# A change to a kernel

A Trainium2 kernel in raw Bass. Each change is traced through the code before it is run; then its result is given, and at the end why.

## The inputs

From the reference program:

~~~python
D_MODEL = 1024
BATCH = 1
SEQ = 256
DEPTH = 2
NSA_HEADS = 8
NSA_KV_GROUPS = 2
NSA_HPG = NSA_HEADS // NSA_KV_GROUPS
NSA_HEAD_DIM = 64
CMP_LEN = 32
CMP_STRIDE = 16
SLC_BLOCK = 64
N_SELECT = 16
WINDOW = 512
Q_BLOCK = 128
FORCE_SCORE = 1.0e4
RET_HEADS = 8
RET_QK_DIM = 64
RET_V_DIM = 128
RET_CHUNK = 128
ROPE_BASE = 10000.0
REL_BUCKETS = 32
REL_MAX_EXACT = 16
REL_MAX_DIST = 2048
N_EXPERTS = 16
N_GROUPS = 4
EXPERTS_PER_GROUP = N_EXPERTS // N_GROUPS
TOP_K = 2
D_EXPERT = 512
MOE_BLOCK = 128
DN_ALPHA = (2 * DEPTH) ** 0.25
DN_BETA = (8 * DEPTH) ** -0.25
LN_EPS = 1e-5
GN_EPS = 1e-5
NEG_INF = -1e30
W_NSA_Q = NSA_HEADS * NSA_HEAD_DIM
W_NSA_KV = NSA_KV_GROUPS * NSA_HEAD_DIM
W_NSA_GATE = NSA_HEADS * 3
W_RET_QK = RET_HEADS * RET_QK_DIM
W_RET_V = RET_HEADS * RET_V_DIM
IN_WIDTHS = (W_NSA_Q, W_NSA_KV, W_NSA_KV, W_NSA_KV, W_NSA_KV, W_NSA_KV, W_NSA_KV, W_NSA_GATE,
             W_RET_QK, W_RET_QK, W_RET_V, W_RET_V, D_MODEL, D_MODEL)
def setup_inputs(seed: int = 0) -> dict:
    key = jax.random.key(seed)
    ks = jax.random.split(key, 18)
    def nrm(k, shape, scale):
        return jax.random.normal(k, shape, jnp.float32) * scale
    return {
        'x': nrm(ks[0], (BATCH, SEQ, D_MODEL), 1.0),
        'w_in': nrm(ks[1], (DEPTH, D_MODEL, D_IN), D_MODEL ** -0.5),
        'cmp_pos': nrm(ks[2], (DEPTH, 2, CMP_LEN, NSA_HEAD_DIM), 0.1),
        'cmp_w1': nrm(ks[3], (DEPTH, 2, CMP_LEN * NSA_HEAD_DIM, NSA_HEAD_DIM), (CMP_LEN * NSA_HEAD_DIM) ** -0.5),
        'cmp_w2': nrm(ks[4], (DEPTH, 2, NSA_HEAD_DIM, NSA_HEAD_DIM), NSA_HEAD_DIM ** -0.5),
        'w_br_a': nrm(ks[5], (DEPTH, W_NSA_Q, D_MODEL), W_NSA_Q ** -0.5),
        'w_br_b': nrm(ks[6], (DEPTH, W_RET_V, D_MODEL), W_RET_V ** -0.5),
        'w_o': nrm(ks[7], (DEPTH, D_MODEL, D_MODEL), D_MODEL ** -0.5 * DN_BETA),
        'ln1_g': 1.0 + nrm(ks[8], (DEPTH, D_MODEL), 0.02),
        'ln1_b': nrm(ks[9], (DEPTH, D_MODEL), 0.02),
        'w_router': nrm(ks[10], (D_MODEL, N_EXPERTS), D_MODEL ** -0.5),
        'router_bias': nrm(ks[11], (N_EXPERTS,), 0.01),
        'moe_w_gate': nrm(ks[12], (DEPTH, N_EXPERTS, D_MODEL, D_EXPERT), D_MODEL ** -0.5),
        'moe_w_up': nrm(ks[13], (DEPTH, N_EXPERTS, D_MODEL, D_EXPERT), D_MODEL ** -0.5),
        'moe_w_down': nrm(ks[14], (DEPTH, N_EXPERTS, D_EXPERT, D_MODEL), D_EXPERT ** -0.5 * DN_BETA),
        'ln2_g': 1.0 + nrm(ks[15], (DEPTH, D_MODEL), 0.02),
        'ln2_b': nrm(ks[16], (DEPTH, D_MODEL), 0.02),
        'rel_bias': nrm(ks[17], (REL_BUCKETS, NSA_HEADS), 0.2),
    }
def setup_inputs(seed=0):
    import zlib
    import numpy as np
    out = dict(_drawn_inputs(seed))
    spreads = {}
    factors = {'rel_bias': 3.436}
    for name, (base, spread) in spreads.items():
        noise = np.random.default_rng([zlib.crc32(name.encode()), seed]).standard_normal(out[name].shape)
        drawn = base * np.exp(spread * noise) if base else spread * noise
        out[name] = __import__('jax').numpy.asarray(drawn.astype(out[name].dtype))
    for name, factor in factors.items():
        out[name] = (out[name] * factor).astype(out[name].dtype)
    return out
~~~

## The kernel

This version passes the check below. Parts that the changes do not touch are left out, as marked.

~~~python
import concourse.bass as bass
from concourse import mybir
from contextlib import ExitStack
F32 = mybir.dt.float32
F32R = mybir.dt.float32r
ALU = mybir.AluOpType
ACT = mybir.ActivationFunctionType
AX = mybir.AxisListType
P = 128
D = 1024
SEQ = 256
DEPTH = 2
NT = SEQ // P
KD = D // P
NH = 8
HD = 64
GROUPS = 2
HPG = NH // GROUPS
NSTRIDE, NLEN = 16, 32
NC = (SEQ - NLEN) // NSTRIDE + 1
CP = 16
L2 = NLEN // 2
NE = 16
EG = 4
FE = 512
NG3 = 3 * NH
ALPHA = float((2 * DEPTH) ** 0.25)
LN_EPS = 1e-5
MASKED = -1e30
SLOT = KD * 512
RING = 8
O_Q, O_KC, O_KW = 0, 512, 1024
O_QR, O_KR, O_VR, O_GR, O_MA, O_MB = 1304, 1816, 2328, 3352, 4376, 5400
ROW = 6424
CHUNKS = [("in", O_Q, 512), ("in", O_KC, 512), ("in", O_KW, 280), ("in", O_QR, 512), ("in", O_KR, 512),
          ("in", O_VR, 512), ("in", O_VR + 512, 512), ("in", O_GR, 512), ("in", O_GR + 512, 512),
          ("in", O_MA, 512), ("in", O_MA + 512, 512), ("br_a", 0, 1024),
          ("in", O_MB, 512), ("in", O_MB + 512, 512), ("br_b", 0, 512), ("br_b", 512, 512),
          ("o", 0, 512), ("o", 512, 512)]
NCH = len(CHUNKS)
MRAW = 4
EXPERT_SLOT = (2, 3, 0, 1, 4, 5, 6, 7)
SLOTS = 64
PAIRS = NE // 2
STEPS = [("xT", t, c) for t in range(NT) for c in range(2)]
# ... lines 46 to 49 left out
for _h in range(NH):
    STEPS += [("T", _h)] + ([("S", _h + 2)] if _h < NH - 2 else []) + [_side[_h]]
    if _h < 2:
        STEPS += [("rot", _h + 2)]
    STEPS += [("V", _h)] + ([("N", _h + 2)] if _h < NH - 2 else [])
STEPS += [_side[8], ("ST", 0)]
_side = [("ma", i) for i in range(4)] + [("wa", i) for i in range(4)]
for _h in range(NH):
    STEPS += [_side[_h]] + ([("ST", _h + 1)] if _h < NH - 1 else []) + [("Y", _h)]
STEPS += [("GN",)] + [("mb", i) for i in range(4)]
STEPS += [("ybT", t, c) for t in range(NT) for c in range(2)]
# ... lines 61 to 66 left out
LAST = {0: ("q", 1), 1: ("ksvs",), 2: ("gate",), 3: ("qr", 1), 4: ("kr", 1), 5: ("vr", 0, 1), 6: ("vr", 1, 1),
# ... lines 68 to 71 left out
SPLIT_AFTER = {0: (("xT", 0, 1), ("xT", 0, 1)), 1: (("xT", 1, 1), ("q", 0)), 2: (("q", 1), ("kcvc",)), 3: (("ksvs",), ("kwvw",)),
# ... lines 73 to 81 left out
SOFT_AT = {s: i for i, s in enumerate([s for s in STEPS if s[0] in ("S", "CS", "route")])}
EXP_AT = {s: i for i, s in enumerate([s for s in STEPS if s[0] in ("N", "CN", "route")])}
CHUNK_OF = {"q": 0, "kcvc": 1, "ksvs": 1, "kwvw": 2, "gate": 2, "qr": 3, "kr": 4}
PJ = [s for s in STEPS if s[0] in ("q", "kcvc", "ksvs", "kwvw", "gate", "qr", "kr", "vr", "gr", "ma", "mb", "H", "KC")]
TP, SC, PV = [], [], []
# ... lines 87 to 92 left out
        SC.append(_s)
    if _s[0] == "S":
        SC += [_s + (0,), _s + (1,)]
    if _s[0] == "Y" or (_s[0] == "V" and _s[1] % 2):
        PV.append(_s)
PJ_AT = {s: i for i, s in enumerate(PJ)}
TP_AT = {s: i for i, s in enumerate(TP)}
SC_AT = {s: i for i, s in enumerate(SC)}
PV_AT = {s: i for i, s in enumerate(PV)}
LO_AT = {s: i for i, s in enumerate([s for s in TP if s[0] in ("xT", "ybT")])}
C_ID, C_SWAP, C_COS, C_SIN, C_CADD, C_CMUL, C_BLK, C_EIDX, C_GIDX = 0, 128, 256, 512, 768, 800, 832, 840, 856
C_TRI, C_ONES, C_IOTA = 860, 988, 1116
NCONST = 1180
FWD, FWD0, REV = 528, 272, 384
class Signal:
    def __init__(self, sem, per_layer, credit=0):
        self.sem, self.per_layer, self.credit = sem, per_layer, credit
    def at(self, l, n):
        return l * self.per_layer + n + self.credit
    def after(self, n):
        return n + self.credit
def build(nc, t):
    with ExitStack() as ctx:
        def sb(name, *shape):
            return ctx.enter_context(nc.sbuf_tensor(name, [P, *shape], F32))
        def sb_both(name, *shape):
            tensor = sb(name, *shape)
            size = 4
            for n in shape:
                size *= n
            return tensor, nc.alloc_sbuf_tensor_at(name + "_r", [P, *shape], F32R, offset=nc.sbuf_base - size)
        def bank(name):
            return ctx.enter_context(nc.psum_tensor(name, [P, 512], F32))
        def sem(name, per_layer=0, credit=0):
            return Signal(ctx.enter_context(nc.semaphore(name)), per_layer, credit)
        ring, ring_r = zip(*[sb_both(f"slot{i}", SLOT) for i in range(RING)])
        def blocks(a, slot_, half, width=SEQ):
            return a[slot_][:, half * KD * SEQ:(half + 1) * KD * SEQ].rearrange("p (k s) -> p k s", s=width)
        xT, xT_r = blocks(ring, 6, 0), blocks(ring_r, 6, 0)
        xhi_r = blocks(ring_r, 6, 1)
        ybT, ybT_r = blocks(ring, 7, 0), blocks(ring_r, 7, 0)
        bias = blocks(ring, 7, 1)
        x = sb("x", NT, D)
        merged, merged_r = sb_both("merged", KD, SEQ)
        qz = merged
        qrz = ybT
        lnw, lnw_r = sb_both("lnw", 2, D)
        krT = lnw[:, 0, :].rearrange("p (b s) -> p b s", s=SEQ)
        yaT = lnw[:, 1, :].rearrange("p (b s) -> p b s", s=SEQ)
        vr = sb("vr", NT, D)
        gateb = vr[:].rearrange("p t d -> p (t d)").rearrange("p (b s) -> p b s", s=SEQ)
        yb = sb("yb", NT, D)
        yraw = sb("yraw", NT, D)
        decay = bias
        kTd, kTd_r = sb_both("kTd", GROUPS, 2, SEQ)
        vn = sb("vn", NT, 2, P)
        sbuf_s = sb("scores", 768)
        pT = sb("pT", 768)
        const = sb("const", NCONST)
        wrt = sb("wrt", KD, NE)
        bcmp = sb("bcmp", NT, NH, CP)
        scmp = sb("scmp", NT * NH, CP)
        pcT = sb("pcT", SEQ)
        vcz = sb("vcz", NH, HD)
        kcd = sb("kcd", GROUPS, CP)
        gk = sb("gk", GROUPS, NC)
        gv = sb("gv", GROUPS, HPG, CP)
        gates = sb("gates", NT, NG3)
        w2 = sb("w2", HD)
        pos = sb("pos", 2, L2)
        small = sb("small", 512)
        cmpw = vr[:].rearrange("p a d -> p (a d)").rearrange("p (v l m) -> p v l m", v=2, l=L2)
        yflat = yraw[:].rearrange("p t d -> p (t d)")
        kv2 = yflat[:, 0:1024].rearrange("p (v g s) -> p v g s", v=2, g=GROUPS)
# ... lines 167 to 189 left out
        acc = merged[:].rearrange("p k s -> p (k s)").rearrange("p (t d) -> p t d", t=NT)
        key = sb("key", NT, NE + 2)
        wpad = sb("wpad", NT, NE + 2)
        passes_sb = ctx.enter_context(nc.sbuf_tensor("passes", [P, 1], mybir.dt.int32))
        for name, rows_, o, n in (("s_rel4", P, 0, 4 * NH), ("s_rev", 32, 40, REV), ("s_fwd", P, 440, FWD),
                                  ("s_neg", NH, 1000, REV), ("s_rows", NH, 1400, REV)):
            t[name] = ybf[0:rows_, o:o + n]
        t["s_rb"] = sb("router_bias_rows", NE)[:]
        ident = const[:, C_ID:C_ID + P]
        cosT = const[:, C_COS:C_COS + SEQ]
        sinT = const[:, C_SIN:C_SIN + SEQ]
        at = [0]
        def piece(n):
            at[0] += n
            return small[:, at[0] - n:at[0]]
        nmax, psum4, r4 = piece(4), piece(4), piece(4)
        cmax, csum, crec = piece(16), piece(16), piece(16)
# ... lines 207 to 210 left out
        lmv = piece(4).rearrange("p (t n) -> p t n", t=NT)
        rt = sb("rt", 12, NT, NE)
        npf = sb("passes_float", 4)
        pj = [bank(f"pj{i}") for i in range(2)]
# ... lines 215 to 234 left out
        disp_made, disp_ready, key_moved = sem("disp_made"), sem("disp_ready"), sem("key_moved")
        xg_ready, xg_done = sem("xg_ready", 0, 2), sem("xg_done")
        g_ready, u_ready, silu_done, h_ready = sem("g_ready"), sem("u_ready"), sem("silu_done"), sem("h_ready")
        dt_ready, dt_done = sem("dt_ready", 0, 1), sem("dt_done", 0, 1)
        ht_ready, ht_done = sem("ht_ready"), sem("ht_done", 0, 1)
        y_ready, y_done = sem("y_ready"), sem("y_done", 0, 2)
        c_ready, acc_done = sem("c_ready"), sem("acc_done", 0, 4)
        dve_step, sp_paced, pe_paced, dve_paced = sem("dve_step"), sem("sp_paced"), sem("pe_paced"), sem("dve_paced")
        out_done = sem("out_done")
        rows_dram = nc.dram_tensor("bias_rows", [NH, REV], F32)
        PITCH = REV + P
        SHIFTED = PITCH * P + P
        shift_dram = nc.dram_tensor("bias_shifted", [NH, SHIFTED], F32)
        shift_out = sem("shift_out")
        def w_in(l, o, n):
            return t["w_in"][l].rearrange("(k p) n -> p k n", p=P)[:, :, o:o + n]
        def chunk_source(l, n):
            kind, o, width = CHUNKS[n]
            if kind == "in":
                return w_in(l, o, width), KD * width
            if kind == "br_a":
                return t["w_br_a"][l].rearrange("(k p) n -> p k n", p=P), 4 * D
            name = "w_br_b" if kind == "br_b" else "w_o"
            return t[name][l].rearrange("(k p) n -> p k n", p=P)[:, :, o:o + width], KD * width
        def slot(i, k, width, ring=ring):
            return ring[i][:, 0:k * width].rearrange("p (k n) -> p k n", k=k)
        def chunk_parts(n):
            k, width = (4, D) if CHUNKS[n][0] == "br_a" else (KD, CHUNKS[n][2])
            return slot(MRAW + n % 2, k, width, ring_r), slot(n % MRAW, k, width, ring_r)
        def weights_in(eng, l, n):
            eng.wait_ge(split_done.sem, split_done.at(l, 2 * n + 2))
        def wait_chunk_used(eng, l, n):
            if LAST[n] in PJ_AT:
                eng.wait_ge(pj_ready.sem, pj_ready.at(l, PJ_AT[LAST[n]] + 1))
            else:
                eng.wait_ge(sc_ready.sem, sc_ready.at(l, SC_AT[LAST[n]] + 1))
        block = ctx.enter_context(nc.Block())
        @block.sync
        def _(sp):
            def load(n, dst_floats, src, k, width):
                dst = slot(n % MRAW, k, width)
                for a in (0, 64):
                    sp.dma_start(dst[a:a + 64], src[a:a + 64]).then_inc(landed[n % MRAW].sem, 16)
            def load_expert(l, i, pair, u, odd):
                src = t[("moe_w_gate", "moe_w_up", "moe_w_down")[i]][l].rearrange("e a b -> (e a) b")
                rows, width = (D, FE) if i < 2 else (FE, D)
                src = src[bass.ds((pair * 2 + u) * rows, rows), :].rearrange("(k p) n -> p k n", p=P)
                j = 6 + u if i == 0 and odd else 2 * i + u
                dst = slot(EXPERT_SLOT[j], rows // P, width)
                for a in (0, 64):
                    sp.dma_start(dst[a:a + 64], src[a:a + 64]).then_inc(landed_e[j].sem, 16)
            def load_gate(l, pair, g, odd):
                sp.wait_ge(g_ready.sem, g_ready.after(g - 1))
                sp.sem_inc(sp_paced.sem, 1)
                for u in range(2):
                    load_expert(l, 0, pair, u, odd)
            def load_up_down(l, pair, g, odd):
                for i, freed in ((1, u_ready), (2, y_ready)):
                    sp.wait_ge(freed.sem, freed.after(g * i))
                    sp.sem_inc(sp_paced.sem, 1)
                    for u in range(2):
                        load_expert(l, i, pair, u, odd)
            def load_rest(l, g0):
                with sp.Fori(0, PAIRS // 2 - 1) as two:
                    for odd in range(2):
                        pair = sp.snap(two * 2 + 2 + odd)
                        load_gate(l, pair, sp.snap(g0 + pair), odd)
                        load_up_down(l, sp.snap(pair - 1), sp.snap(g0 + pair - 1), 1 - odd)
                load_up_down(l, PAIRS - 1, g0 + (PAIRS - 1), 1)
            pairs_before = 0
            for l in range(DEPTH):
                for n in range(NCH):
                    if n >= MRAW:
                        wait_chunk_used(sp, l, n - MRAW)
                    elif l > 0 and n % 2 == 0:
                        freed = (u_ready, g_ready)[n // 2]
                        sp.wait_ge(freed.sem, freed.after(pairs_before))
                        sp.sem_inc(sp_paced.sem, 1)
                    if l == 0 and n == 0:
                        for tile in range(NT):
                            sp.dma_start(x[:, tile, :], t["x"][0, tile * P:(tile + 1) * P, :]).then_inc(x_in.sem, 16)
                    src, floats = chunk_source(l, n)
                    load(n, floats, src, *((4, D) if CHUNKS[n][0] == "br_a" else (KD, CHUNKS[n][2])))
                for u in range(2):
                    wait_chunk_used(sp, l, NCH - 4 + u)
                    load_expert(l, 0, 0, u, 0)
                sp.wait_ge(sc_ready.sem, sc_ready.at(l, SC_AT[("wb", 3)] + 1))
                load_expert(l, 0, 1, 1, 1)
                for i in (1, 2):
                    for u in range(2):
                        wait_chunk_used(sp, l, NCH - 2 + u)
                        load_expert(l, i, 0, u, 0)
                sp.wait_ge(sc_ready.sem, sc_ready.at(l, SC_AT[("R", NT - 1)] + 1))
                load_expert(l, 0, 1, 0, 1)
                load_rest(l, pairs_before)
                sp.wait_ge(passes_ready.sem, passes_ready.at(l, 1))
                passes = sp.value_load(passes_sb[0:1, 0:1], min_val=1, max_val=SEQ // SLOTS)
                with sp.If(passes > 1):
                    with sp.Fori(1, passes) as r:
                        g0 = sp.snap(pairs_before + r * PAIRS)
                        load_gate(l, 0, g0, 0)
                        load_gate(l, 1, sp.snap(g0 + 1), 1)
                        load_up_down(l, 0, g0, 0)
                        load_rest(l, g0)
                pairs_before = sp.snap(pairs_before + passes * PAIRS)
            for tile in range(NT):
                sp.wait_ge(x_ready.sem, x_ready.at(DEPTH - 1, 3 + tile))
                sp.dma_start(t["out"][0, tile * P:(tile + 1) * P, :], x[:, tile, :]).then_inc(out_done.sem, 16)
            sp.wait_ge(out_done.sem, 32)
        @block.gpsimd
        def _(pool):
            def zero_halves(l, buf, n):
                for i, (rows, first) in enumerate(((slice(64, P), 0), (slice(0, 64), 1))):
                    pool.memset(buf[rows, first:NH:2, :], 0.0).then_inc(zeroed.sem, 1)
                    pool.wait_ge(zeroed.sem, zeroed.at(l, n + i + 1))
            def load_bias():
                pool.dma_start(bias, bass.AP(shift_dram, P - 1, [[PITCH, P], [SHIFTED, NH], [1, SEQ]])).then_inc(toep_in.sem, 16)
            pool.memset(t["s_rel4"], 0.0).then_inc(zero_once.sem, 1)
            pool.memset(kcd[:], 0.0).then_inc(zero_once.sem, 1)
            pool.memset(gv[:], 0.0).then_inc(zero_once.sem, 1)
            pool.wait_ge(zero_once.sem, 1)
            for j in range(4):
                pool.dma_start(t["s_rel4"][32 * j:32 * j + 32, NH * j:NH * j + NH], t["rel_bias"]).then_inc(rel_in.sem, 16)
            pool.wait_ge(zero_once.sem, 3)
            for l in range(DEPTH):
                if l == 0:
                    zero_halves(l, qz, 0)
                    pool.wait_ge(setup_rows.sem, 1)
                    pool.dma_start(rows_dram[:, :], t["s_rows"]).then_inc(rows_out.sem, 16)
                    zero_halves(l, qrz, 2)
                    pool.wait_ge(rows_out.sem, 16)
                    pool.dma_start(bass.AP(shift_dram, 0, [[PITCH + 1, P], [SHIFTED, NH], [1, REV]]),
                                   bass.AP(rows_dram, 0, [[0, P], [REV, NH], [1, REV]])).then_inc(shift_out.sem, 16)
                    pool.wait_ge(shift_out.sem, 16)
                    load_bias()
                else:
                    pool.wait_ge(x_ready.sem, x_ready.at(l - 1, 4))
                    zero_halves(l, qz, 0)
                    load_bias()
                for v in range(2):
                    pool.dma_start(cmpw[:, v], t["cmp_w1"][l, v].rearrange("(l q) m -> q l m", q=P)).then_inc(cw_in.sem, 16)
                    pool.dma_start(w2[64 * v:64 * v + 64, :], t["cmp_w2"][l, v]).then_inc(cw_in.sem, 16)
                    pool.dma_start(pos[:, v, :], t["cmp_pos"][l, v]).then_inc(cw_in.sem, 16)
                if l == 0:
                    pool.dma_start(wrt[:], t["w_router"].rearrange("(k p) e -> p k e", p=P)).then_inc(router_in.sem, 16)
                    pool.dma_start(t["s_rb"], t["router_bias"].rearrange("(a e) -> a e", a=1).broadcast_to([P, NE])).then_inc(router_in.sem, 16)
                else:
                    zero_halves(l, qrz, 2)
                pool.wait_ge(sc_done.sem, sc_done.at(l, SC_AT[("S", NH - 1, NT - 1)] + 1))
                pool.dma_start(decay, t["c_decay"]).then_inc(decay_in.sem, 16)
                pool.wait_ge(sc_ready.sem, sc_ready.at(l, SC_AT[("wa", 3)] + 1))
                for i, name in enumerate(("ln1_g", "ln1_b")):
                    pool.dma_start(lnw[:, i, :], t[name][l:l + 1, :].broadcast_to([P, D])).then_inc(lnw_in.sem, 16)
                pool.wait_ge(x_ready.sem, x_ready.at(l, 2))
                for i, name in enumerate(("ln2_g", "ln2_b")):
                    pool.dma_start(lnw[:, i, :], t[name][l:l + 1, :].broadcast_to([P, D])).then_inc(lnw_in.sem, 16)
        @block.tensor
        def _(pe):
# ... lines 393 to 395 left out
            def take(banks, done, index, l, step):
                i = index[step]
                pe.wait_ge(done.sem, done.at(l, max(i - 1, 0)))
                if index is TP_AT and i >= 2 and TP[i - 2] in LO_AT:
                    pe.wait_ge(lo_done.sem, lo_done.at(l, LO_AT[TP[i - 2]] + 1))
                return banks[i % 2]
            def split_product(out, stationary, moving, nk):
                for k in range(nk):
                    for n, (a, b) in enumerate(((0, 0), (0, 1), (1, 0))):
                        ins = mm(out, stationary(a, k), moving(b, k), start=(k == 0 and n == 0), stop=(k == nk - 1 and n == 2))
                return ins
            def columns(out, chunk, col, parts=x_parts, nk=KD):
                w = chunk_parts(chunk)
                return split_product(out, lambda a, k: w[a][:, k, col:col + P], lambda b, k: parts[b][:, k, :], nk)
            def rows(tile, out, chunk, col, width, parts=x_parts):
                w = chunk_parts(chunk)
                return split_product(out, lambda a, k: parts[a][:, k, tile * P:(tile + 1) * P],
                                     lambda b, k: w[b][:, k, col:col + width], KD)
            def bias_products():
                pe.wait_ge(rel_in.sem, 64)
                pe.wait_ge(setup_in.sem, 48)
                mm(sc[0][0:NH, 0:REV], t["s_rel4"][0:32, 0:NH], t["s_rev"], start=True, stop=True).then_inc(setup_mm.sem, 1)
                for qt in range(NT):
                    for c in range(0, CP, 4):
                        o = FWD0 + qt * P - NSTRIDE * c - (NLEN - 1)
                        ins = mm(sc[1][:, (qt * CP + c) * NH:(qt * CP + c + 4) * NH], t["s_fwd"][:, o:o + P], t["s_rel4"],
                                 start=True, stop=True)
                ins.then_inc(setup_mm.sem, 1)
            pairs_before = gathers_before = 0
            for l in range(DEPTH):
                for step in STEPS:
                    kind = step[0]
                    if kind in ("xT", "x1T", "ybT"):
                        _, tile, c = step
                        if c == 0:
# ... lines 431 to 434 left out
                            elif l == 0:
                                pe.wait_ge(consts_in.sem, 16)
                                pe.wait_ge(x_in.sem, 32)
                            else:
                                pe.wait_ge(x_ready.sem, x_ready.at(l - 1, 3 + tile))
                        src = yb if kind == "ybT" else x
                        b = take(tp, tp_done, TP_AT, l, step)
                        for i in range(4):
# ... lines 443 to 521 left out
                    elif kind == "rot":
                        i = step[1]
                        src = ("qr", "kr")[i // 2], i % 2
                        pe.wait_ge(pj_done.sem, pj_done.at(l, PJ_AT[src] + 1))
                        b = take(sc, sc_done, SC_AT, l, step)
                        mm(b[:], const[:, C_SWAP:C_SWAP + P], rraw[:, i % 2].rearrange("p b s -> p (b s)"),
# ... lines 528 to 620 left out
                    elif kind == "K":
# ... lines 622 to 627 left out
                        mm(b[:, 2 * NE:3 * NE], ones, oh[:, 0, :], start=True, stop=False)
                        mm(b[:, 2 * NE:3 * NE], ones, oh[:, 1, :], start=False, stop=True).then_inc(sc_ready.sem, 1)
                def gather(c, x_no):
                    pe.wait_ge(disp_ready.sem, disp_ready.after(x_no + 1))
                    pe.sem_inc(pe_paced.sem, 1)
                    for i in range(4):
                        for tile in range(NT):
                            k = 4 * c + i
                            ins = mm(pv[c][:, i * P:(i + 1) * P], x[:, tile, k * P:(k + 1) * P],
                                     disp[:, tile].rearrange("p e s -> p (e s)"), start=(tile == 0), stop=(tile == NT - 1))
                    ins.then_inc(xg_ready.sem, 1)
# ... lines 639 to 644 left out
                with pe.Fori(0, passes) as r:
# ... lines 646 to 650 left out
                    with pe.Fori(0, PAIRS // 2) as two:
                        for odd in range(2):
# ... lines 653 to 688 left out
                            for half in range(2):
                                pe.wait_ge(y_done.sem, y_done.after(g * 2 - 1 + half))
                                pe.sem_inc(pe_paced.sem, 1)
                                for f in range(4):
# ... lines 693 to 697 left out
                            for half in range(2):
                                pe.wait_ge(y_done.sem, y_done.after(g * 2 + 1 + half))
                                if half == 1:
                                    pe.wait_ge(xg_done.sem, xg_done.after(xn * 2 + 4))
# ... lines 702 to 708 left out
        def _(act):
            A = act.activation
# ... lines 711 to 718 left out
            for l in range(DEPTH):
# ... lines 720 to 814 left out
                        act.wait_ge(soft_in.sem, soft_in.at(l, SOFT_AT[("S", h)] + 1))
# ... lines 816 to 835 left out
                def take_gathered(c, x_no):
                    act.wait_ge(xg_ready.sem, xg_ready.after(x_no * 2 + 1 + c))
                    A(xg[:, 4 * c:4 * c + 4, :], pv[c][:].rearrange("p (k s) -> p k s", s=P), ACT.Copy).then_inc(xg_done.sem, 1)
                act.wait_ge(passes_ready.sem, passes_ready.at(l, 1))
                passes = act.value_load(passes_sb[0:1, 0:1], min_val=1, max_val=SEQ // SLOTS)
                with act.Fori(0, passes) as r:
# ... lines 842 to 845 left out
                    with act.Fori(0, PAIRS) as pair:
# ... lines 847 to 856 left out
                        for half in range(2):
                            act.wait_ge(y_ready.sem, y_ready.after(g * 2 + 1 + half))
                            A(ysb[:, half * 512:(half + 1) * 512], sc[half][:], ACT.Copy).then_inc(y_done.sem, 1)
                pairs_before = act.snap(pairs_before + passes * PAIRS)
                gathers_before = act.snap(gathers_before + passes * (PAIRS + 1))
# ... lines 862 to 865 left out
        def _(dve):
# ... lines 867 to 869 left out
            def then(ins):
                ins.then_inc(dve_step.sem, 1)
                steps_done[0] += 1
                dve.wait_ge(dve_step.sem, steps_done[0])
            def norm(l, which, src, tile):
                xt, st_, one = x[:, tile, :], src[:, tile, :], slice(tile, tile + 1)
                for c in range(2):
                    ins = v.bn_stats(lstats[:, tile, c, :], st_[:, c * 512:(c + 1) * 512])
                then(ins)
                then(v.bn_aggr(lmv[:, tile, :], lstats[:, tile].rearrange("p c n -> p (c n)")))
                v.tensor_scalar(vare[:, one], lmv[:, tile, 1:2], LN_EPS, None, ALU.add).then_inc(var_ready.sem, 1)
                v.wait_ge(lnw_in.sem, lnw_in.at(l, 32 * (which + 1)))
                v.scalar_tensor_tensor(out=xt, in0=st_, scalar=lmv[:, tile, 0:1], in1=lnw[:, 0, :], op0=ALU.subtract, op1=ALU.mult)
# ... lines 883 to 886 left out
            def route(l, b):
                lg, pr, sel, msk, o1, o2, tmp, both = (rt[:, i] for i in (0, 1, 2, 3, 4, 5, 11, 6))
                w = wpad[:, :, 0:NE]
                pair6 = rt[:, 7:10].rearrange("p a t e -> p (a t e)")[:, 0:48].rearrange("p (t g s) -> p t g s", t=NT, g=EG)
                g4 = rt[:, 10].rearrange("p t e -> p (t e)")
                gs, ge = (g4[:, i * 8:i * 8 + 8].rearrange("p (t g) -> p t g", t=NT) for i in range(2))
                s2 = g4[:, 16:18]
                s2b = g4[:, 18:20]
                wide = [P, NT, NE]
                def grp(a):
                    return a.rearrange("p t (g s) -> p t g s", g=EG)
                def b2(a):
                    return a.rearrange("p (t a) -> p t a", a=1).broadcast_to(wide)
                def b2g(a):
                    return a.rearrange("p (t a) -> p t a", a=1).broadcast_to([P, NT, EG])
                eidx = const[:, C_EIDX:C_EIDX + NE].rearrange("p (a e) -> p a e", a=1).broadcast_to(wide)
                gidx = const[:, C_GIDX:C_GIDX + EG].rearrange("p (a e) -> p a e", a=1).broadcast_to([P, NT, EG])
                rb = t["s_rb"].rearrange("p (a e) -> p a e", a=1).broadcast_to(wide)
                TT = v.tensor_tensor
                then(v.tensor_reduce(s2, b, AX.X, ALU.max))
                TT(lg, b, b2(s2), ALU.subtract).then_inc(soft_in.sem, 1)
                v.wait_ge(exp_done.sem, exp_done.at(l, len(EXP_AT)))
                then(v.tensor_reduce(s2, lg, AX.X, ALU.add))
                then(v.reciprocal(s2b, s2))
                then(TT(pr, lg, b2(s2b), ALU.mult))
                then(TT(sel, pr, rb, ALU.add))
                sg = grp(sel)
                TT(pair6[:, :, :, 0:3], sg[:, :, :, 0:3], sg[:, :, :, 1:4], ALU.add)
                TT(pair6[:, :, :, 3:5], sg[:, :, :, 0:2], sg[:, :, :, 2:4], ALU.add)
                then(TT(pair6[:, :, :, 5:6], sg[:, :, :, 0:1], sg[:, :, :, 3:4], ALU.add))
                then(v.tensor_reduce(gs, pair6, AX.X, ALU.max))
                then(v.tensor_reduce(s2, gs, AX.X, ALU.max))
                then(TT(ge, gs, b2g(s2), ALU.is_equal))
                then(TT(gs, ge, gidx, ALU.mult))
                then(v.tensor_reduce(s2, gs, AX.X, ALU.max))
                then(TT(ge, gs, b2g(s2), ALU.is_equal))
                ins = v.tensor_scalar(grp(msk), ge.rearrange("p t (g s) -> p t g s", s=1).broadcast_to([P, NT, EG, EG]),
                                      -MASKED, MASKED, ALU.mult, ALU.add)
                then(ins)
                then(TT(msk, msk, sel, ALU.add))
                for pick in (o1, o2):
                    then(v.tensor_reduce(s2, msk, AX.X, ALU.max))
                    then(TT(tmp, msk, b2(s2), ALU.is_equal))
                    then(TT(tmp, tmp, eidx, ALU.mult))
                    then(v.tensor_reduce(s2, tmp, AX.X, ALU.max))
                    then(TT(pick, tmp, b2(s2), ALU.is_equal))
                    if pick is o1:
                        then(v.scalar_tensor_tensor(out=msk, in0=o1, scalar=3 * MASKED, in1=msk, op0=ALU.mult, op1=ALU.add))
                TT(both, o1, o2, ALU.add).then_inc(oh_ready.sem, 1)
                v.wait_ge(oh_ready.sem, oh_ready.at(l, 1))
                then(TT(tmp, both, pr, ALU.mult))
                then(v.tensor_reduce(s2, tmp, AX.X, ALU.add))
                then(v.reciprocal(s2b, s2))
                then(TT(w, tmp, b2(s2b), ALU.mult))
            def bias_sums():
                dve.wait_ge(setup_mm.sem, 1)
                v.tensor_tensor(t["s_rows"], sc[0][0:NH, 0:REV], t["s_neg"], ALU.add).then_inc(setup_rows.sem, 1)
                dve.wait_ge(setup_mm.sem, 2)
                cadd = const[:, C_CADD:C_CADD + NT * CP].rearrange("p (t a c) -> p t a c", t=NT, a=1)
                v.tensor_tensor(bcmp[:], sc[1][:, 0:NT * NH * CP].rearrange("p (t c h) -> p t h c", t=NT, c=CP),
                                cadd.broadcast_to([P, NT, NH, CP]), ALU.add).then_inc(setup_bc.sem, 1)
            cmul = const[:, C_CMUL:C_CMUL + NT * CP].rearrange("p (t a c) -> p t a c", t=NT, a=1)
            pairs_before = gathers_before = passes_before = 0
            for l in range(DEPTH):
                for step in STEPS:
# ... lines 952 to 965 left out
                    elif kind == "split":
                        n = step[1]
                        floats, half = chunk_source(l, n)[1], step[2]
                        o = slice(half * floats // 2, (half + 1) * floats // 2)
                        v.wait_ge(hi_done.sem, hi_done.at(l, 2 * n + half + 1))
                        raw = ring[n % MRAW][:, o]
                        v.tensor_tensor(ring_r[n % MRAW][:, o], raw, ring_r[MRAW + n % 2][:, o].bitcast(F32), ALU.subtract)\
# ... lines 973 to 991 left out
                    elif kind == "VC":
                        blk = const[:, C_BLK:C_BLK + NH].rearrange("p (h d) -> p h d", d=1).broadcast_to([P, NH, HD])
                        v.tensor_tensor(vcz[:], b[:, 0:HD].rearrange("p (h d) -> p h d", h=1).broadcast_to([P, NH, HD]), blk,
                                        ALU.mult).then_inc(sc_done.sem, 1)
                    elif kind == "CS":
                        v.tensor_tensor(scmp[:].rearrange("p n c -> p (n c)"), b[:, 0:NT * NH * CP],
                                        bcmp[:].rearrange("p t h c -> p (t h c)"), ALU.add).then_inc(sc_done.sem, 1)
                        v.wait_ge(sc_done.sem, sc_done.at(l, i + 1))
                        then(v.tensor_reduce(cmax, scmp[:], AX.X, ALU.max))
                        v.tensor_tensor(scmp[:], scmp[:], cmax.rearrange("p (n c) -> p n c", c=1).broadcast_to([P, NT * NH, CP]),
                                        ALU.subtract).then_inc(soft_in.sem, 1)
                    elif kind == "CN":
                        v.wait_ge(exp_done.sem, exp_done.at(l, EXP_AT[("CN",)] + 1))
                        sview = scmp[:].rearrange("p (t h) c -> p t h c", t=NT)
                        then(v.tensor_tensor(sview, sview, cmul.broadcast_to([P, NT, NH, CP]), ALU.mult))
                        then(v.tensor_reduce(csum, scmp[:], AX.X, ALU.add))
                        then(v.tensor_scalar(csum, csum, 1e-30, None, ALU.max))
                        then(v.reciprocal(crec, csum))
                        v.wait_ge(pj_done.sem, pj_done.at(l, PJ_AT[("gate",)] + 1))
                        then(v.tensor_tensor(crec.rearrange("p (t h) -> p t h", t=NT), crec.rearrange("p (t h) -> p t h", t=NT),
                                             gates[:, :, 0:NG3:3], ALU.mult))
                        v.tensor_tensor(scmp[:], scmp[:], crec.rearrange("p (n c) -> p n c", c=1).broadcast_to([P, NT * NH, CP]),
                                        ALU.mult).then_inc(p_ready.sem, 1)
                    elif kind == "S":
                        h = step[1]
# ... lines 1017 to 1019 left out
                        for qt in range(NT):
# ... lines 1021 to 1024 left out
                            v.tensor_tensor(s[:, o:o + 2 * n].rearrange("p (r k) -> p r k", r=2),
                                            sc[i % 2][:, 0:2 * n].rearrange("p (r k) -> p r k", r=2),
                                            bias[:, h:h + 1, SEQ - n:SEQ].broadcast_to([P, 2, n]), ALU.add).then_inc(sc_done.sem, 1)
                        v.wait_ge(sc_done.sem, sc_done.at(l, i))
                        v.tensor_reduce(nmax[:, 0:2], s[:, 0:SEQ].rearrange("p (r k) -> p r k", r=2), AX.X, ALU.max, negate=True)
# ... lines 1030 to 1032 left out
                    elif kind == "N":
# ... lines 1034 to 1036 left out
                        r22 = r4.rearrange("p (t r) -> p t r", t=NT)
                        then(v.tensor_tensor(r22, r22, gates[:, :, 3 * h + 1:3 * h + 3], ALU.mult))
                        for qt in range(NT):
                            n = (qt + 1) * P
                            s = scores[h % 2][:, qt * SEQ:qt * SEQ + 2 * n].rearrange("p (r k) -> p r k", r=2)
                            ins = v.tensor_tensor(s, s, r4[:, 2 * qt:2 * qt + 2].rearrange("p (r k) -> p r k", k=1).broadcast_to([P, 2, n]),
                                                  ALU.mult)
                        ins.then_inc(p_ready.sem, 1)
                    elif kind == "V" and step[1] % 2:
# ... lines 1046 to 1048 left out
                    elif kind == "rot":
                        r = step[1]
                        half = [P, 2, SEQ]
                        sinb = sinT.rearrange("p (b s) -> p b s", b=1).broadcast_to(half)
                        cosb = cosT.rearrange("p (b s) -> p b s", b=1).broadcast_to(half)
                        v.tensor_tensor(rtmp, b[:].rearrange("p (b s) -> p b s", b=2), sinb, ALU.mult)
                        then(v.tensor_tensor(rsum, rraw[:, r % 2], cosb, ALU.mult))
                        if r < 2:
                            v.wait_ge(zeroed.sem, zeroed.at(l, 4))
                            v.tensor_tensor(qrz[0:64, 4 * r:4 * r + 4:2, :], rtmp[0:64], rsum[0:64], ALU.add)
                            v.tensor_tensor(qrz[64:P, 4 * r + 1:4 * r + 4:2, :], rtmp[64:P], rsum[64:P], ALU.add)\
                                .then_inc(sc_done.sem, 1)
                        else:
                            v.tensor_tensor(krT[:, 2 * (r - 2):2 * (r - 2) + 2, :], rtmp, rsum, ALU.add).then_inc(sc_done.sem, 1)
                        v.wait_ge(sc_done.sem, sc_done.at(l, i + 1))
                    elif kind == "ST":
# ... lines 1065 to 1069 left out
                        s = st[:, h % 2, :]
                        v.tensor_tensor(s[:, 0:SEQ], b[:, 0:SEQ], decay[:, h, :], ALU.mult)
                        v.tensor_tensor(s[:, SEQ:SEQ + P], b[:, SEQ:SEQ + P], decay[:, h, 0:P], ALU.mult).then_inc(sc_done.sem, 1)
                    elif kind == "Y":
                        h = step[1]
# ... lines 1075 to 1083 left out
                    elif kind == "GN":
# ... lines 1085 to 1087 left out
                        then(ins)
                        v.tensor_scalar(vare.rearrange("p (t h) -> p t h", t=NT), mv[:, :, :, 1], LN_EPS, None, ALU.add)\
                            .then_inc(var_ready.sem, 1)
                        v.wait_ge(sqrt_done.sem, sqrt_done.at(l, 1))
                        then(v.reciprocal(rstd, sdev))
                        for tile in range(NT):
                            for h in range(NH):
                                y = yraw[:, tile, h * P:(h + 1) * P]
                                ins = v.tensor_scalar(y, y, mv[:, tile, h, 0:1], rstd[:, tile * NH + h:tile * NH + h + 1],
                                                      ALU.subtract, ALU.mult)
                        then(ins)
                        v.wait_ge(pj_done.sem, pj_done.at(l, PJ_AT[("gr", 1, 1)] + 1))
                        for tile in range(NT):
                            ins = v.tensor_tensor(yb[:, tile, :], yb[:, tile, :], yraw[:, tile, :], ALU.mult)
                        ins.then_inc(yb_ready.sem, 1)
                    elif kind in ("wa", "wb"):
                        j = step[1]
                        m = merged[:, 2 * j:2 * j + 2, :]
                        product = b[:].rearrange("p (b s) -> p b s", b=2)
                        if kind == "wa":
                            v.wait_ge(pj_done.sem, pj_done.at(l, PJ_AT[("ma", j)] + 1))
                            v.tensor_tensor(m, product, m, ALU.mult).then_inc(sc_done.sem, 1)
                        else:
                            v.wait_ge(pj_done.sem, pj_done.at(l, PJ_AT[("mb", j)] + 1))
                            g = gateb[:, 2 * j:2 * j + 2, :]
                            then(v.tensor_tensor(g, product, g, ALU.mult))
                            v.tensor_tensor(m, m, g, ALU.add).then_inc(sc_done.sem, 1)
                    elif kind == "wo":
                        _, c, tile = step
                        xs = x[:, tile, c * 512:(c + 1) * 512]
                        v.scalar_tensor_tensor(out=xs, in0=xs, scalar=ALPHA, in1=b[:], op0=ALU.mult, op1=ALU.add)\
                            .then_inc(sc_done.sem, 1)
                    elif kind == "LN1":
                        v.wait_ge(sc_done.sem, sc_done.at(l, SC_AT[("wo", 1, step[1])] + 1))
                        norm(l, 0, x, step[1])
                    elif kind == "R":
                        v.tensor_copy(rt[:, 6, step[1], :], b[:, 0:NE]).then_inc(sc_done.sem, 1)
                    elif kind == "route":
                        v.wait_ge(sc_done.sem, sc_done.at(l, SC_AT[("R", NT - 1)] + 1))
                        route(l, rt[:, 6])
                    elif kind == "K":
                        both, pad = rt[:, 6], [P, NT, 2]
                        rank = b[:, 0:NT * NE].rearrange("p (t e) -> p t e", t=NT)
                        if l == 0:
                            v.memset(key[:, :, NE:NE + 2], -1.0)
                            v.memset(wpad[:, :, NE:NE + 2], 0.0)
                        ks = key[:, :, 0:NE]
                        then(v.scalar_tensor_tensor(out=ks, in0=rank, scalar=1.0, in1=both, op0=ALU.add, op1=ALU.mult))
                        v.tensor_scalar(ks, ks, -1.0, None, ALU.add)
                        most, over = npf[:, 0:1], npf[:, 1:4]
                        then(v.tensor_reduce(most, b[:, 2 * NE:3 * NE], AX.X, ALU.max))
                        for i in range(3):
                            ins = v.tensor_scalar(over[:, i:i + 1], most, float(SLOTS * (i + 1)), None, ALU.is_gt)
                        then(ins)
                        then(v.tensor_reduce(most, over, AX.X, ALU.add))
                        then(v.tensor_scalar(passes_sb[:], most, 1.0, None, ALU.add))
                        v.sem_inc(passes_ready.sem, 1)
                        v.sem_inc(sc_done.sem, 1)
                def dispatch(pair, x_no, g):
                    wide = [P, NT, 2, SLOTS]
                    iota = const[:, C_IOTA:C_IOTA + SLOTS].rearrange("p (t e s) -> p t e s", t=1, e=1).broadcast_to(wide)
                    cols = bass.ds(pair * 2, 2)
                    v.wait_ge(xg_ready.sem, xg_ready.after(x_no * 2))
                    v.wait_ge(dt_ready.sem, dt_ready.after(g))
                    v.sem_inc(dve_paced.sem, 1)
                    v.tensor_tensor(disp, iota, key[:, :, cols].rearrange("p t (e s) -> p t e s", s=1).broadcast_to(wide), ALU.is_equal)\
                        .then_inc(disp_made.sem, 1)
                    v.wait_ge(disp_made.sem, disp_made.after(x_no + 1))
                    v.sem_inc(dve_paced.sem, 1)
                    v.tensor_tensor(dispw, disp, wpad[:, :, cols].rearrange("p t (e s) -> p t e s", s=1).broadcast_to(wide), ALU.mult)\
                        .then_inc(disp_ready.sem, 1)
                v.wait_ge(passes_ready.sem, passes_ready.at(l, 1))
                passes = v.value_load(passes_sb[0:1, 0:1], min_val=1, max_val=SEQ // SLOTS)
                with dve.Fori(0, passes) as r:
                    x0 = v.snap(gathers_before + r * (PAIRS + 1))
                    g0 = v.snap(pairs_before + r * PAIRS)
                    dispatch(0, x0, g0)
                    with dve.Fori(0, PAIRS) as pair:
                        g = v.snap(g0 + pair)
                        dispatch(v.snap(pair + 1), v.snap(x0 + pair + 1), v.snap(g + 1))
                        v.wait_ge(u_ready.sem, u_ready.after(g + 1))
                        v.wait_ge(silu_done.sem, silu_done.after(g + 1))
                        v.sem_inc(dve_paced.sem, 1)
                        v.tensor_tensor(hh, hs, pj[1][:], ALU.mult).then_inc(h_ready.sem, 1)
                        for half in range(2):
                            for tile in range(NT):
                                i = 2 * half + tile
                                v.wait_ge(c_ready.sem, c_ready.after(g * 4 + 1 + i))
                                v.wait_ge(acc_done.sem, acc_done.after(g * 4 - 3 + i))
                                v.sem_inc(dve_paced.sem, 1)
                                xs = acc[:, tile, half * 512:(half + 1) * 512]
                                v.tensor_tensor(xs, xs, (pj, pv)[half][tile][:], ALU.add).then_inc(acc_done.sem, 1)
                    v.wait_ge(disp_ready.sem, disp_ready.after(x0 + PAIRS + 1))
                    v.sem_inc(dve_paced.sem, 1)
                    v.tensor_scalar(key[:], key[:], -float(SLOTS), None, ALU.add).then_inc(key_moved.sem, 1)
                    v.wait_ge(key_moved.sem, key_moved.after(v.snap(passes_before + r) + 1))
                    v.sem_inc(dve_paced.sem, 1)
# ... lines 1185 to 1191 left out
def _constants():
    import numpy as np
    f = np.float32
    def bucket(n):
        n = np.maximum(n, 0)
        nf = np.maximum(n, 1).astype(f)
        large = 16 + (np.log(nf / f(16)) / f(np.log(2048 / 16)) * f(16)).astype(np.int32)
        return np.where(n < 16, n, np.minimum(large, 31))
    def onehot(dist):
        return (bucket(dist)[None, :] == np.arange(32)[:, None]).astype(f)
    pack = np.zeros((P, NCONST), f)
    pack[:, C_ID:C_ID + P] = np.eye(P)
    swap = np.zeros((P, P), f)
    for d in range(P):
        if d % 64 < 32:
            swap[d + 32, d] = -1.0
        else:
            swap[d - 32, d] = 1.0
    pack[:, C_SWAP:C_SWAP + P] = swap
    inv = (f(10000.0) ** (-np.arange(32, dtype=f) * f(2.0) / f(64))).astype(f)
    ang = (np.arange(SEQ, dtype=f)[None, :] * inv[:, None]).astype(f)
    pack[:, C_COS:C_COS + SEQ] = np.tile(np.cos(ang), (4, 1))
    pack[:, C_SIN:C_SIN + SEQ] = np.tile(np.sin(ang), (4, 1))
    tok = (np.arange(NT)[None, :, None] * P + np.arange(P)[:, None, None])
    end = np.arange(CP)[None, None, :] * NSTRIDE + NLEN - 1
    ok = (end <= tok) & (np.arange(CP)[None, None, :] < NC)
    pack[:, C_CADD:C_CADD + 32] = np.where(ok, 0, MASKED).reshape(P, 32)
    pack[:, C_CMUL:C_CMUL + 32] = ok.astype(f).reshape(P, 32)
    pack[:, C_BLK:C_BLK + NH] = (np.arange(P)[:, None] // CP == np.arange(NH)[None, :])
    pack[:, C_EIDX:C_EIDX + NE] = NE - np.arange(NE)
    pack[:, C_GIDX:C_GIDX + EG] = EG - np.arange(EG)
    pack[:, C_TRI:C_TRI + P] = np.triu(np.ones((P, P)), 1)
    pack[:, C_ONES:C_ONES + P] = 1.0
    pack[:, C_IOTA:C_IOTA + SLOTS] = np.arange(SLOTS)
    lg = np.log(1.0 - 2.0 ** (-5.0 - np.arange(NH)))
    diff = np.arange(SEQ)[None, :] - np.arange(P)[:, None]
    decay = np.where(diff[:, None, :] >= 0, np.exp(np.maximum(diff, 0)[:, None, :] * lg[None, :, None]), 0.0) * HD ** -0.5
    neg = np.where(np.arange(REV) > SEQ - 1, MASKED, 0.0)
    return {
        "c_pack": pack, "c_decay": decay.astype(f), "c_neg": np.tile(neg, (NH, 1)).astype(f),
        "c_rev": onehot(SEQ - 1 - np.arange(REV)), "c_fwd": np.concatenate([onehot(np.arange(FWD) - FWD0 - NSTRIDE * j) for j in range(4)]),
    }
def launch_program(nc, t):
    build(nc, t)
_INS = ["x", "w_in", "cmp_pos", "cmp_w1", "cmp_w2", "w_br_a", "w_br_b", "w_o", "ln1_g", "ln1_b",
        "w_router", "router_bias", "moe_w_gate", "moe_w_up", "moe_w_down", "ln2_g", "ln2_b", "rel_bias"]
def kernel(**inputs):
# ... lines 1239 to 1247 left out
    for name, a in given.items():
        arrays[f"in_{name}"] = a
        t[name] = nc.dram_tensor(f"in_{name}", a.shape, mb.dt.from_np(a.dtype), kind="ExternalInput").ap()
    t["out"] = nc.dram_tensor("out_0", (1, SEQ, D), mb.dt.float32, kind="ExternalOutput").ap()
    launch_program(nc, t)
    r = run(nc, [arrays], core_ids=[0])
    return r.results[0]["out_0"]
~~~

## The check

Each version is built for the chip and then run in the instruction-level simulator with its race detector on. The run must end, and the outputs must be finite and agree with the reference within bounds. A version can fail by a data race, a semaphore race, a deadlock, NaN or inf, wrong values, a read of memory that it has not written, or a refusal by the build. The simulator fills memory that was never written with NaN and refuses most reads of bytes that still belong to an earlier tile.

## Change 1, to the kernel above

~~~diff
--- before.py
+++ after.py
@@ -126,8 +126,8 @@
         def sem(name, per_layer=0, credit=0):
             return Signal(ctx.enter_context(nc.semaphore(name)), per_layer, credit)
         ring, ring_r = zip(*[sb_both(f"slot{i}", SLOT) for i in range(RING)])
-        def blocks(a, slot_, half, width=SEQ):
-            return a[slot_][:, half * KD * SEQ:(half + 1) * KD * SEQ].rearrange("p (k s) -> p k s", s=width)
+        def blocks(a, slot_, half):
+            return a[slot_][:, half * KD * SEQ:(half + 1) * KD * SEQ].rearrange("p (k s) -> p k s", s=SEQ)
         xT, xT_r = blocks(ring, 6, 0), blocks(ring_r, 6, 0)
         xhi_r = blocks(ring_r, 6, 1)
         ybT, ybT_r = blocks(ring, 7, 0), blocks(ring_r, 7, 0)
@@ -271,7 +271,7 @@
         block = ctx.enter_context(nc.Block())
         @block.sync
         def _(sp):
-            def load(n, dst_floats, src, k, width):
+            def load(n, src, k, width):
                 dst = slot(n % MRAW, k, width)
                 for a in (0, 64):
                     sp.dma_start(dst[a:a + 64], src[a:a + 64]).then_inc(landed[n % MRAW].sem, 16)
@@ -313,8 +313,8 @@
                     if l == 0 and n == 0:
                         for tile in range(NT):
                             sp.dma_start(x[:, tile, :], t["x"][0, tile * P:(tile + 1) * P, :]).then_inc(x_in.sem, 16)
-                    src, floats = chunk_source(l, n)
-                    load(n, floats, src, *((4, D) if CHUNKS[n][0] == "br_a" else (KD, CHUNKS[n][2])))
+                    src, _ = chunk_source(l, n)
+                    load(n, src, *((4, D) if CHUNKS[n][0] == "br_a" else (KD, CHUNKS[n][2])))
                 for u in range(2):
                     wait_chunk_used(sp, l, NCH - 4 + u)
                     load_expert(l, 0, 0, u, 0)
@@ -1131,9 +1131,6 @@
                         if l == 0:
                             v.memset(key[:, :, NE:NE + 2], -1.0)
                             v.memset(wpad[:, :, NE:NE + 2], 0.0)
-                        ks = key[:, :, 0:NE]
-                        then(v.scalar_tensor_tensor(out=ks, in0=rank, scalar=1.0, in1=both, op0=ALU.add, op1=ALU.mult))
-                        v.tensor_scalar(ks, ks, -1.0, None, ALU.add)
                         most, over = npf[:, 0:1], npf[:, 1:4]
                         then(v.tensor_reduce(most, b[:, 2 * NE:3 * NE], AX.X, ALU.max))
                         for i in range(3):
@@ -1142,6 +1139,9 @@
                         then(v.tensor_reduce(most, over, AX.X, ALU.add))
                         then(v.tensor_scalar(passes_sb[:], most, 1.0, None, ALU.add))
                         v.sem_inc(passes_ready.sem, 1)
+                        ks = key[:, :, 0:NE]
+                        then(v.scalar_tensor_tensor(out=ks, in0=rank, scalar=1.0, in1=both, op0=ALU.add, op1=ALU.mult))
+                        v.tensor_scalar(ks, ks, -1.0, None, ALU.add)
                         v.sem_inc(sc_done.sem, 1)
                 def dispatch(pair, x_no, g):
                     wide = [P, NT, 2, SLOTS]
~~~

### Trace

1. Hunks in order.
   - `blocks` loses `width` and uses `s=SEQ`.
   - `load` loses `dst_floats`.
   - Its call drops `floats`.
   - In `K` on the Vector queue, the three `ks` lines leave their place before the `npf` chain.
   - They return after `v.sem_inc(passes_ready.sem, 1)` and before `v.sem_inc(sc_done.sem, 1)`. They touch `key`, `rt[:, 6]`, the `K` score bank and `dve_step`.

2. `blocks`: the printed calls are `blocks(ring, 6, 0)`, `blocks(ring_r, 6, 0)`, `blocks(ring_r, 6, 1)`, the pair for slot 7 and `blocks(ring, 7, 1)`. None passes a width, so each keeps shape [128, 8, 256]. Lines 167 to 189 are left out and are not guessed at.

3. `load`: does any caller still pass the old argument? The one printed call becomes `load(n, src, *((4, D) ...))`, giving n, src, k, width. The body never used `dst_floats`. `load_expert` issues its own DMAs, and the split step takes its size from `chunk_source(l, n)[1]`. Transfers and `landed` counts are unchanged.

4. Does the earlier `passes_ready` release another engine too soon? `passes_sb` is written under `then(...)`, so its value is complete before the increment. SP's passes wait follows `load_rest`. ACT's `take_gathered` waits on `xg_ready`. PE's `gather` waits on `disp_ready`, which DVE raises only in `dispatch`, after the moved operations are issued and the rank read is waited for. The printed lines show no PE write of the rank bank before that; the start of PE's pass loop is left out.

5. Is the `K` bank freed too early? `rank` is read by the `scalar_tensor_tensor`, which `then` waits for before `sc_done` is raised. The following `tensor_scalar(ks, ks, ...)` reads and writes only SBUF. The bank is safe, and the number of `then` calls is the same, so `steps_done` still matches.

6. Inside the moved group: the `scalar_tensor_tensor` writes `ks`, and `then` waits on `dve_step`. The in-place `tensor_scalar` therefore reads finished values. Its own write carries no increment. In the former order, `then(v.tensor_reduce(most, ...))` and four more waited operations stood after it. Those waits now all precede it.

7. What separates that write from the first reader of `key`? The printed sequence on DVE is:
   - `v.tensor_scalar(ks, ks, -1.0, None, ALU.add)`
   - `v.sem_inc(sc_done.sem, 1)`
   - wait on `passes_ready`, `value_load`, `Fori`, `snap`
   - `dispatch(0, x0, g0)`, with two waits and `v.sem_inc(dve_paced.sem, 1)`
   - `tensor_tensor(disp, iota, key[:, :, cols] ..., ALU.is_equal)`

   No datapath instruction stands between the write and the read, unless an unprinted step follows `K`. PE's step chain ends in `K`, just before `gather`, and so does DVE's, just before `dispatch`.

8. Could one of those waits cover it? Layer 0, `x_no = 0`, `g = 0`: `xg_ready.after(0)` is 2, its credit, and `dt_ready.after(0)` is 1, its credit. Neither depends on `key`. `passes_ready` at layer 0 needs 1, raised before the group. In layer 1 the first two count gathers and transposes of layer 0, and `passes_ready` was again raised before the moved writes. The last `dve_step` wait covers the `scalar_tensor_tensor`, not the later `tensor_scalar`.

9. Does either `sem_inc` signal completion? It is a sequencer operation. The Trainium skill's PSUM page says an increment on a sequencer instruction can fire while the engine instruction is still in flight. The Vector engine page says the pipeline drain does not make a same-engine read after write safe, and that AWS's compiler treats one as needing a semaphore. The read covers columns 0 and 1 of both tiles of `key`, which are bytes just written.

10. Later trips: `dispatch(pair + 1)` for pair 0 to 7 reads columns 2 to 17. The `disp_made` wait of the first dispatch belongs to an instruction after the `tensor_scalar`, so in-order completion covers these. At the end of a pass, the `key` shift is followed by a `key_moved` wait before the next pass reads it, so only each layer's first dispatch is bare.

11. Columns 16 and 17: the layer 0 memsets of `key` and `wpad` precede all the `then` operations of `K`. Their reader comes much later. This closes.

12. Ranking: the unordered write and read of `key` occurs in layer 0 on every schedule, before any expert result. Stale ranks could also give wrong values, but the detector meets the missing order first. No wait cycle and no illegal operand was found. The forecast is a data race between the in-place `tensor_scalar` on `ks` and the first `is_equal` of `dispatch`.

Verdict before the run: it fails with a data race (chance of passing: 6 in 100).

### Result

The version failed with a data race.

~~~text
RaceCondition: Single-core race (core 0)
READ(key) without proper synchronization with prior op WRITE(key) which is DVE instruction #298, but this READ is only synchronized with DVE instructions through #297.
Prior Instruction I-7074 : DVE TensorScalarPtr wait:S[dve_step]>=74 out=[dt.float32@key_set:[[36, 128], [18, 2], [1, 16]]] in=[dt.float32@key_set:[[36, 128], [18, 2], [1, 16]], -1] op0=AluOpType.add reverse0=False op1=AluOpType.bypass reverse1=False apply_transpose=False is_tensor_scalar_addr=False is_scalar_tensor_tensor=False is_tensor_tensor_scan=False negate_second_output=False 
Current Instruction I-7104 : DVE TensorTensor out=[dt.float32@vr_set+1024:[[2048, 128], [1, 256]]] in=[dt.float32@const_set+1116:[[1180, 128], [0, 2], [0, 2], [1, 64]], dt.float32@key_set:[[36, 128], [18, 2], [1, 2], [0, 64]]] op=AluOpType.is_equal  update:S[disp_made]++1
~~~

## Trying a fix

Step 7 found this fault: write #298 is `v.tensor_scalar(ks, ks, -1.0, None, ALU.add)`, read I-7104 is the first `is_equal` of `dispatch`, and `dve_step>=74` covers only through #297. The repair can supply a completion wait on that write; `then(...)` does so.

~~~diff
--- before.py
+++ after.py
@@ -1142,5 +1142,5 @@
                         ks = key[:, :, 0:NE]
                         then(v.scalar_tensor_tensor(out=ks, in0=rank, scalar=1.0, in1=both, op0=ALU.add, op1=ALU.mult))
-                        v.tensor_scalar(ks, ks, -1.0, None, ALU.add)
+                        then(v.tensor_scalar(ks, ks, -1.0, None, ALU.add))
                         v.sem_inc(sc_done.sem, 1)
                 def dispatch(pair, x_no, g):
~~~

The in-place write now increments `dve_step`, and DVE waits for it before `sc_done` and `dispatch`, so the read of `key` is ordered in both layers. `then` raises `steps_done` by one per layer in step with the semaphore, outside any `Fori`. The wait depends on nothing but DVE, so no cycle arises. The early `passes_ready` still follows the finished `passes_sb`. The left-out lines carry a small risk that `dve_step` is counted elsewhere. Chance of passing: 95 in 100.

The patched version passed the check.

The added wait orders the read after the completed in-place write, so it cures the fault and not just the report. The passing run agrees with this; nothing was run on a chip. The early `passes_ready` and both signature clean-ups stay. The patch gives up letting `sc_done` rise while that write is in flight. Nothing else printed needs the same mend: the later `key` shift has its own `key_moved` wait. No hunk was tested alone.

## Why change 1 failed

A Vector write without an increment is ordered before a reader on the same queue only if a later completed wait covers it or an explicit drain comes between. Before the change, four waited operations after the bare `tensor_scalar` did that. The rule rests on the message and on the Trainium skill's Vector engine page, which measured consecutive operations. Here sequencer work lies between, so harm on a chip is possible but unclear, and not run.

The trace in hindsight. The forecast was right, by the real cause. Steps 7 and 8 decided it. Step 6 is false in "four more waited operations stood after it": after `then(v.tensor_reduce(most, ...))` there are three more, the `over` group, the second `tensor_reduce` and the `passes_sb` write, four in all. The patched version bears out the cause: it adds the one wait found missing and passes. The wrong values mentioned in step 12 stay not run. Steps 2, 4 and 7 rested partly on left-out lines, and said so or made it a condition.

To carry over. When Vector instructions move past waited operations on the same queue, find for each moved write without an increment which later completed wait covers it before its first reader. A `sem_inc` on the sequencer does not count as one.
